# A change to a kernel

A Trainium2 kernel in Tile for eight cores. Each change is traced through the code before it is run; then its result is given, and at the end why.

## The inputs

From the reference program:

~~~python
D_MODEL = 1024
BATCH = 1
SEQ = 512
DEPTH = 2
DEC_BATCH = 1
DEC_SEQ = 512
PAST_LEN = 128
N_MIXERS = 2
EXPAND = 2
D_INNER = EXPAND * D_MODEL
N_HEADS = 8
DA_HEAD_DIM = D_INNER // (2 * N_HEADS)
DA_V_DIM = 2 * DA_HEAD_DIM
DA_QK_WIDTH = 2 * N_HEADS * DA_HEAD_DIM
DA_IN = 2 * DA_QK_WIDTH + 2 * D_INNER
ROPE_THETA = 10000.0
Q_BLOCK = 128
RET_QK_DIM = D_MODEL // N_HEADS
RET_V_DIM = D_INNER // N_HEADS
RET_QK_WIDTH = N_HEADS * RET_QK_DIM
RET_IN = 2 * RET_QK_WIDTH + 2 * D_INNER
RET_CHUNK = 128
RET_ROT_BASE = 10000.0
N_ATTN_LAYERS = (DEPTH + 1) // 2
N_RET_LAYERS = DEPTH // 2
NORM_EPS = 1e-6
SUBLN_EPS = 1e-5
kernel_name = "diffattn_retnet_bidir_encoder"
_drawn_inputs = setup_float32
def setup_float32(seed: int = 0) -> dict:
    key = jax.random.key(0)
    ks = jax.random.split(key, 16)
    f32 = jnp.float32
    base_decay = jnp.log(-jnp.log1p(-(2.0 ** (-5.0 - jnp.arange(N_HEADS, dtype=f32)))))
    return {
        "x_prompt": jax.random.normal(ks[0], (BATCH, SEQ, D_MODEL), f32),
        "x_sample": jax.random.normal(ks[1], (DEC_BATCH, DEC_SEQ, D_MODEL), f32),
        "norm_g": 1.0 + 0.02 * jax.random.normal(ks[2], (DEPTH, D_MODEL), f32),
        "da_w_in": jax.random.normal(ks[3], (N_ATTN_LAYERS, D_MODEL, DA_IN), f32) * D_MODEL ** -0.5,
        "da_lambda_q1": 0.1 * jax.random.normal(ks[4], (N_ATTN_LAYERS, DA_HEAD_DIM), f32),
        "da_lambda_k1": 0.1 * jax.random.normal(ks[5], (N_ATTN_LAYERS, DA_HEAD_DIM), f32),
        "da_lambda_q2": 0.1 * jax.random.normal(ks[6], (N_ATTN_LAYERS, DA_HEAD_DIM), f32),
        "da_lambda_k2": 0.1 * jax.random.normal(ks[7], (N_ATTN_LAYERS, DA_HEAD_DIM), f32),
        "da_subln_g": 1.0 + 0.02 * jax.random.normal(ks[8], (N_ATTN_LAYERS, DA_V_DIM), f32),
        "da_w_out": jax.random.normal(ks[9], (N_ATTN_LAYERS, D_INNER, D_MODEL), f32) * D_INNER ** -0.5,
        "ret_w_in": jax.random.normal(ks[10], (N_RET_LAYERS, D_MODEL, RET_IN), f32) * D_MODEL ** -0.5,
        "ret_decay_fwd": base_decay[None] + 0.1 * jax.random.normal(ks[11], (N_RET_LAYERS, N_HEADS), f32),
        "ret_decay_bwd": base_decay[None] + 0.1 * jax.random.normal(ks[12], (N_RET_LAYERS, N_HEADS), f32),
        "ret_subln_g": 1.0 + 0.02 * jax.random.normal(ks[13], (N_RET_LAYERS, RET_V_DIM), f32),
        "ret_w_out": jax.random.normal(ks[14], (N_RET_LAYERS, D_INNER, D_MODEL), f32) * D_INNER ** -0.5,
        "final_norm_g": 1.0 + 0.02 * jax.random.normal(ks[15], (D_MODEL,), f32),
    }
def setup_float32(seed=0):
    import zlib
    import numpy as np
    out = dict(_drawn_inputs(seed))
    spreads = {}
    factors = {'da_lambda_q1': 6.61, 'da_subln_g': 5.263, 'ret_subln_g': 5.626, 'final_norm_g': 2.862}
    for name, (base, spread) in spreads.items():
        noise = np.random.default_rng([zlib.crc32(name.encode()), seed]).standard_normal(out[name].shape)
        drawn = base * np.exp(spread * noise) if base else spread * noise
        out[name] = __import__('jax').numpy.asarray(drawn.astype(out[name].dtype))
    for name, factor in factors.items():
        out[name] = (out[name] * factor).astype(out[name].dtype)
    return out
def setup_inputs():
    return {k: jnp.asarray(v).astype(jnp.bfloat16) for k, v in setup_float32(0).items()}
~~~

## The kernel

This version passes the check below. Parts that the changes do not touch are left out, as marked.

~~~python
import math
import numpy as np
import ml_dtypes
import concourse.bass as bass
from concourse import mybir
BF = mybir.dt.bfloat16
F32 = mybir.dt.float32
AF = mybir.ActivationFunctionType
ALU = mybir.AluOpType
AX = mybir.AxisListType
GROUPS = [list(range(8))]
S = 512
HD = 128
NORM_EPS = 1e-6
SUBLN_EPS = 1e-5
# ... lines 16 to 19 left out
def _tables():
    pos = np.arange(S, dtype=np.float32)
    inv0 = (10000.0 ** (-np.arange(0, HD, 2, dtype=np.float32) / HD)).astype(np.float32)
    inv1 = (1.0 / (10000.0 ** np.linspace(0.0, 1.0, HD // 2, dtype=np.float32))).astype(np.float32)
    out = []
    for inv in (inv0, inv1):
        ang = inv[:, None] * pos[None, :]
        c, s = np.cos(ang), np.sin(ang)
        out.append(np.concatenate([c, c], 0))
# ... lines 29 to 58 stand in the diff
        self.bufs, self.tasks, self.release, self.bias = bufs, {}, {}, 0.0
    def add(self, name, eng, dur, fn, deps=(), acq=(), rel=(), at=0.0, prio=0.0, use=()):
        assert name not in self.tasks, name
        self.tasks[name] = (fn, list(deps))
    def emit(self):
        names, done = list(self.tasks), set()
        assert sorted(ORDER) == list(range(len(names)))
        for i in ORDER:
            fn, deps = self.tasks[names[i]]
            assert done.issuperset(deps), names[i]
            fn()
            done.add(names[i])
def kernel(tc, ins, outs):
    nc = tc.nc
    from contextlib import ExitStack
    with ExitStack() as ctx:
        const = ctx.enter_context(tc.sbuf_pool(name="const", bufs=1))
        wts = ctx.enter_context(tc.sbuf_pool(name="wts", bufs=1))
        act = ctx.enter_context(tc.sbuf_pool(name="act", bufs=1))
        wk = ctx.enter_context(tc.sbuf_pool(name="wk", bufs=2))
        ps = ctx.enter_context(tc.psum_pool(name="ps", bufs=1))
# ... lines 80 to 97 left out
        warm = const.tile([128, 1], F32, name="warm")
        nc.vector.memset(warm[:], 0.0)
        nc.scalar.activation(warm[:], warm[:], AF.Exp)
        w1 = wts.tile([128, 8, 1024], BF, name="w1")
# ... lines 102 to 115 left out
        pair = const.tile([128, 2, 128], F32, name="pair")
# ... lines 117 to 175 left out
        P = Plan(dict(s=4, mm=2, t=2, pre=4, rt1=2, rt2=2, e=2, a=2, og=4, th=2, xn=2))
# ... lines 177 to 190 left out
        G = {}
        def t_slot():
            return ps.tile([128, 512], BF, name="tp", tag="t", bufs=2)[:]
        def send_slot(l, s, qb, ft):
            if s == 0:
                n = f"oT{l}0"
                if n not in G:
                    G[n] = act.tile([128, 8, 2, 64], BF, name=n, tag="oT0")
                return G[n][:, 2 * qb:2 * qb + 2, ft, :]
            g, r = qb // 2, qb % 2 * 4
# ... lines 201 to 203 left out
                return G["oT01"][:, r:r + 4, ft, g * 32:g * 32 + 32]
            if f"oT11{g}" not in G:
                G[f"oT11{g}"] = act.tile([128, 8, 2, 32], BF, name=f"oT11{g}")
            return G[f"oT11{g}"][:, r:r + 4, ft, :]
        def o_slot():
# ... lines 209 to 219 stand in the diff
        def f():
            nc.vector.tensor_copy(gT32[:], G["gp"][:, 0:8])
        P.add("gT32", "DVE", 0.08, f, ["gp"], rel=["gp"])
        def f():
            lprod = const.tile([128, 2, 128], F32, name="lprod")
            nc.vector.tensor_tensor(lprod[:], lq[:, 0:4:2, :], lq[:, 1:4:2, :], ALU.mult)
            lsum = const.tile([128, 2], F32, name="lsum")
            nc.vector.tensor_reduce(lsum[:], lprod[:], AX.X, ALU.add)
            G["lsum"] = lsum
            nc.vector.tensor_scalar(sg[:, 0, :], sgT[:, 0, :], 0.5 * (1.0 - LAMBDA_INIT), None, ALU.mult)
            nc.vector.tensor_scalar(sg[:, 1, :], sgT[:, 1, :], 0.5, None, ALU.mult)
        P.add("lam0", "DVE", 0.9, f, at=18.0)
        def f():
            lexp = const.tile([128, 2], F32, name="lexp")
            nc.scalar.activation(lexp[:], G["lsum"][:], AF.Exp)
            G["lexp"] = lexp
        P.add("lam1", "ACT", 0.1, f, ["lam0"])
        def f():
            lexp = G["lexp"]
            nc.vector.tensor_scalar(nlam[:], lexp[:, 1:2], lexp[:, 0:1], -LAMBDA_INIT, ALU.subtract, ALU.add)
# ... lines 240 to 242 left out
                def f(i=i, two=two):
                    nc.gpsimd.tensor_copy(
                        w2p[:, :, i, two, :],
                        W["w2qk"][:, :, i * 128:(i + 1) * 128].rearrange("p k (j two) -> p k two j", two=2)[:, :, two, :])
# ... lines 247 to 250 left out
        def f():
            nc.gpsimd.iota(it, [[1, 896]], base=-384, channel_multiplier=-1, allow_small_or_imprecise_dtypes=True)
        P.add("iota", "POOL", 0.85, f, at=4.0, prio=-50)
        def f():
            dexp = const.tile([128, 2], F32, name="dexp")
            nc.scalar.activation(dexp[:], dec[:], AF.Exp)
            G["dexp"] = dexp
        P.add("dexp", "ACT", 0.1, f, at=18.0)
        def f():
            dneg = const.tile([128, 1], F32, name="dneg")
            nc.vector.tensor_scalar(dneg[:], G["dexp"][:, 0:1], -1.0, None, ALU.mult)
            nc.vector.tensor_scalar(dp, it, 0.0, dneg[:], ALU.max, ALU.mult)
        P.add("dp0", "DVE", 0.7, f, ["dexp", "iota"], at=24.0)
        def f():
            nc.vector.tensor_scalar(it, it, 0.0, G["dexp"][:, 1:2], ALU.min, ALU.mult)
        P.add("dp1", "DVE", 0.6, f, ["dp0"])
        def f():
            nc.gpsimd.tensor_tensor(dp, dp, it, ALU.add)
        P.add("dp2", "POOL", 2.0, f, ["dp1"], at=24.0)
        def f():
            kbias = const.tile([128, 1], F32, name="kbias")
            nc.vector.memset(kbias[:], -0.5 * math.log(HD))
            nc.scalar.activation(dtab[:], dp, AF.Exp, bias=kbias[:])
        P.add("dtab", "ACT", 1.0, f, ["dp2"])
        def none():
            pass
        def loading(name, dep, durs, at=0.0):
            prev = [dep] if dep else []
            for i, d in enumerate(durs):
# ... lines 280 to 313 stand in the diff
        tabr = act.tile([128, 2, 512], BF, name="tabr")
        for i in range(4):
            at = (4.2, 3.4, 5.0, 5.6)[i]
            for part, lo, hi, tag in (("a", 0, NA, "s"), ("b", NA, 8, "mm")):
                def f(i=i, part=part, lo=lo, hi=hi, tag=tag):
                    tp = ps.tile([128, hi - lo, 128], BF, name="xtp", tag=tag, bufs=P.bufs[tag])
# ... lines 320 to 322 left out
                P.add(f"xT{part}{i}", "PE", 0.1 * (hi - lo), f, at=at, acq=[(tag, f"xtp{part}{i}")], prio=20 - i)
            def f(i=i):
                nc.vector.tensor_tensor(hTa[:, :, i * 128:(i + 1) * 128], G[f"xtpa{i}"][:],
                                        gT[:, 0, 0:NA].unsqueeze(2).to_broadcast([128, NA, 128]), ALU.mult)
            P.add(f"xa{i}", "DVE", 0.73, f, [f"xTa{i}", "gT"], rel=[f"xtpa{i}"])
            def f(i=i):
                for k in range(NA, 8):
                    nc.scalar.activation(hTb[:, k - NA, i * 128:(i + 1) * 128], G[f"xtpb{i}"][:, k - NA, :], AF.Copy,
                                         scale=gT32[:, k:k + 1])
            P.add(f"xb{i}", "ACT", 0.75, f, [f"xTb{i}", "gT32"], rel=[f"xtpb{i}"])
            def f(i=i):
                acc = dss[:, i:i + 1]
                sq = wk.tile([128, 1024], BF, name=f"dsq{i}", tag="e")
                if i < 3:
                    nc.scalar.activation(sq[:], xt[:, i, :], AF.Square, accum_out=acc)
                else:
                    nc.vector.scalar_tensor_tensor(sq[:], xt[:, i, :], 1.0, xt[:, i, :], ALU.mult, ALU.mult,
                                                   accum_out=acc)
            P.add(f"xss{i}", "ACT" if i < 3 else "DVE", 1.1, f, [], at=at, prio=-20)
        def f():
            nc.vector.tensor_scalar(xms[:], dss[:], 1.0 / 1024, NORM_EPS, ALU.mult, ALU.add)
        P.add("xms", "DVE", 0.07, f, [f"xss{i}" for i in range(4)])
        def f():
# ... lines 346 to 354 stand in the diff
        diag = act.tile([128, 4, 128], F32, name="diag", tag="aT0")
        def f():
            for i in range(4):
                nc.vector.tensor_scalar(diag[:, i, :], ident32[:], xr[:, 0, i:i + 1], None, ALU.mult)
        P.add("diag", "DVE", 0.8, f, ["xpow"])
        def f():
            rb = ps.tile([128, 512], F32, name="rb", tag="s", bufs=4)
            for i in range(4):
                nc.tensor.matmul(rb[:, i * 128:(i + 1) * 128], ones[:], diag[:, i, :], start=True, stop=True)
            G["rb"] = rb
        P.add("rb", "PE", 1.0, f, ["diag"], acq=[("s", "rb")])
        def f():
            nc.vector.tensor_tensor(tabr[:], tab[:, 0:2, :], G["rb"][:].unsqueeze(1).to_broadcast([128, 2, 512]), ALU.mult)
        P.add("tabr", "DVE", 1.15, f, ["rb"], rel=["rb"], at=10.5)
        def hk(l, s, k):
            if l == 0 and s == 0:
                return hTa[:, k, :] if k < NA else hTb[:, k - NA, :]
            return st[s]["hT"][:, k, :]
        def rstd_tasks(k, src, deps, at=0.0, pm=0, width=512, use=()):
            def f():
                sq = wk.tile([128, width], BF, name=f"sq{width}")
                G["ss" + k] = wk.tile([128, 1], F32, name="ss")
                nc.scalar.activation(sq[:], src(), AF.Square, accum_out=G["ss" + k][:])
            P.add("ss" + k, "ACT", 0.1 + width / 930, f, deps, at=at, use=use)
            def f():
                mp = ps.tile([128, 1], F32, name="mp", tag="t", bufs=2)[:]
                nc.tensor.matmul(mp, pair[:, pm, :], G["ss" + k][:], start=True, stop=True)
                G["mp" + k] = mp
            P.add("mp" + k, "PE", 0.05, f, ["ss" + k], acq=[("t", "mp" + k)])
            def f():
                G["ms" + k] = wk.tile([128, 1], F32, name="ms")
                nc.vector.tensor_scalar(G["ms" + k][:], G["mp" + k], 1.0 / 1024, NORM_EPS, ALU.mult, ALU.add)
            P.add("ms" + k, "DVE", 0.07, f, ["mp" + k], rel=["mp" + k])
            def f():
                G["r" + k] = wk.tile([128, 1], F32, name="rstd")
                rsqrt(G["r" + k][:], G["ms" + k][:])
            P.add("r" + k, "POOL", 0.5, f, ["ms" + k])
        def gather(l, s, src, deps, open_deps, follow=None, at=0.0):
            k = f"{l}{s}"
            rstd_tasks(k, src, deps, at)
            def f():
                xn = wk.tile([128, 512], BF, name="xn")
                nc.vector.tensor_scalar(xn[:], src(), G["r" + k][:], None, ALU.mult)
                G["xn" + k] = xn
# ... lines 399 to 405 left out
            P.add("tp" + k, "PE", 0.35, f, ["xn" + k], acq=[("t", "tp" + k)], rel=["xn" + k])
            def f():
                hs = act.tile([128, 2, 4, 64], BF, name=f"hs{k}", tag=f"hs{s}")
                G["hs" + k] = hs
                for hf in range(2):
                    nc.vector.tensor_tensor(
                        hs[:, hf], G["tp" + k][:, :, hf, :],
                        gT[:, l, hf * 4:(hf + 1) * 4].unsqueeze(2).to_broadcast([128, 4, 64]), ALU.mult)
            P.add("hs" + k, "DVE", 0.7, f, ["tp" + k, "gT"], rel=["tp" + k])
            def dst():
                st[s]["hT"] = act.tile([128, 8, 512], BF, name=f"hT{k}", tag=f"hT{s}")
                return st[s]["hT"][:]
            def src2():
                h = G["hs" + k][:].rearrange("p a b c -> p (a b) c")
                if s == 0:
# ... lines 421 to 428 stand in the diff
                def f(c=c):
                    if c == 0:
                        G[name] = make()
                    for out, lhs, rhs, first, final in steps[c:c + chunk]:
                        nc.tensor.matmul(out(), lhs(), rhs(), start=first, stop=final)
                d = list(deps) if c == 0 else [f"{name}.{c - chunk}"]
                P.add(f"{name}.{c}" if c + chunk < n else name, "PE", dur * chunk, f, d,
                      acq=[("mm", name)] if c == 0 else [], at=at)
        def mm_tile():
            return ps.tile([128, 512], F32, name="mm", tag="mm", bufs=2)
        def head_proj(n, l, s, lhs, deps, at=0.0):
            proj_tasks(n, [(lambda: G[n][:], lambda k=k: lhs(k), lambda k=k: hk(l, s, k), k == 0, k == 7)
                           for k in range(8)], mm_tile, deps, 0.262, at)
        def token_proj(n, l, s, j, w, c0, deps, at=0.0):
            proj_tasks(n, [(lambda i=i: G[n][:, i % 2 * 256:i % 2 * 256 + 256],
                            lambda i=i, k=k: hk(l, s, k)[:, i * 128:(i + 1) * 128],
                            lambda k=k: w()[:, k, c0:c0 + 256], k == 0, k == 7)
                           for i in (2 * j, 2 * j + 1) for k in range(8)], mm_tile, deps, 0.131, at, chunk=8)
        def vg(l, s, j, w, cv, cg, deps, at=0.0):
# ... lines 448 to 453 left out
            def f():
                if "v" + str(l) not in st[s]:
                    st[s]["v" + str(l)] = act.tile([128, 4, 256], BF, name=f"v{l}{s}", tag=f"v{s}")
# ... lines 457 to 473 left out
            def f():
                if "g" + str(l) not in st[s]:
                    st[s]["g" + str(l)] = act.tile([128, 4, 256], BF, name=f"g{l}{s}", tag=f"g{s}")
                nc.vector.scalar_tensor_tensor(
                    st[s]["g" + str(l)][:, two, :], G["th" + k][:], 1.0,
                    G["gp" + k][:].rearrange("p (a b) -> p a b", a=2), ALU.add, ALU.mult)
            P.add("g" + k, "DVE", 0.66, f, ["th" + k], rel=["gp" + k, "th" + k])
        def rope(k, dst, t0, eng, get_tab, deps, fin):
            def f():
                G["rt1" + k] = wk.tile([128, 512], BF, name="rt1")
                (nc.gpsimd if eng == "POOL" else nc.vector).tensor_tensor(
                    G["rt1" + k][:], G["pre" + k][:], get_tab()[:, t0, :], ALU.mult)
            P.add("rt1" + k, eng, 1.05 if eng == "POOL" else 0.34, f, deps, acq=[("rt1", "rt1" + k)], rel=["pre" + k])
            def f():
                t2 = wk.tile([128, 512], BF, name="rt2")
                G["rt2" + k] = t2
                for a, b in ((0, 64), (64, 0)):
                    nc.vector.tensor_tensor(t2[a:a + 64], G["pre" + k][b:b + 64], get_tab()[b:b + 64, t0 + 1, :], ALU.mult)
            P.add("rt2" + k, "DVE", 0.68, f, deps, acq=[("rt2", "rt2" + k)], rel=["pre" + k])
# ... lines 493 to 513 stand in the diff
                                               ALU.mult, ALU.mult)
            P.add("og" + k, "DVE", 0.36, f, ["or" + k, f"g{l}{s}{qb // 2}"], acq=[("og", "og" + k)], rel=["o" + k])
            def f():
                tp = t_slot()[:, 0:256].rearrange("p (a b) -> p a b", a=2)
                for ft in range(2):
                    nc.tensor.transpose(tp[:, ft, :], G["og" + k][:, ft * 128:(ft + 1) * 128], ident[:])
                G["otp" + k] = tp
            P.add("otp" + k, "PE", 0.16, f, ["og" + k], acq=[("t", "otp" + k)], rel=["og" + k])
            def f():
                for ft in range(2):
                    nc.scalar.activation(send_slot(l, s, qb, ft), G["otp" + k][:, ft, :].rearrange(
                        "p (a b) -> p a b", a=2 if s == 0 else 4), AF.Copy, scale=sg[:, l, ft:ft + 1])
            P.add("oT" + k, "ACT", 0.5, f, ["otp" + k, "lam0"], rel=["otp" + k])
        def o_tile():
            return o_slot()
        def av(l, s, qb, deps):
            k = f"{l}{s}{qb}"
            def f():
                G["o" + k] = o_tile()
                for kb in range(4):
# ... lines 534 to 540 stand in the diff
                G[f"oR{l}{s}{x}"] = act.tile([128, 8, 2 * n], BF, name=f"oR{l}{s}{x}", tag=f"oR{s}{x}")
                return G[f"oR{l}{s}{x}"][:]
# ... lines 543 to 550 stand in the diff
            k, Q = f"{l}{s}{x}", 128 // n
            C = 1024 // Q
            dur = 0.262 * 512 / 512 * (C / 512)
            def add(name, f, d, deps, first):
                P.add(name, "PE", d, f, deps, acq=[(tag, "y" + k)] if first else [], at=at)
            def f():
                G["y" + k] = ps.tile([128, C], F32, name="y", tag=tag, bufs=P.bufs[tag])
                for part in range(2):
                    for q in range(Q):
                        hf, c0 = q * C // 512, q * C % 512
                        nc.tensor.matmul(G["y" + k][q * n:(q + 1) * n, :],
# ... lines 562 to 568 stand in the diff
                        G["y" + k] = ps.tile([128, C], F32, name="y", tag=tag, bufs=P.bufs[tag])
                    oR = G[f"oR{k}"]
                    for kt in range(p * 4, p * 4 + 4):
                        for q in range(Q):
                            nc.tensor.matmul(G["y" + k][q * n:(q + 1) * n, :], oR[:, kt // 2, kt % 2 * n:kt % 2 * n + n],
                                             wo()[:, kt, q * C:(q + 1) * C], start=(kt == 0 and not res), stop=(kt == 15))
                add(f"y{k}" if p == 3 else f"y{k}.{p}", f, 4 * dur,
                    [f"a2a{k}", "ld_wo1" if l == 0 else "ld_wo2"] + ([f"yr{k}"] if res else []) if p == 0 else [f"y{k}.{p - 1}"], p == 0 and not res)
        def residual(s, xres):
            k = f"0{s}"
            def f():
                xn = act.tile([128, 512], F32, name=f"x{k}n")
                nc.vector.tensor_tensor(xn[:], G["y" + k][:], xres(), ALU.add)
                G["x" + k] = xn
            P.add("x" + k, "DVE", 0.66, f, ["y" + k], rel=["y" + k])
            def f():
                G[f"xhi{s}"] = act.tile([128, 512], BF, name=f"xhi{s}")
                nc.gpsimd.tensor_copy(G[f"xhi{s}"][:], G["x" + k][:])
            P.add(f"xhi{s}", "POOL", 0.6, f, ["xn1" + str(s)])
            def f():
                G[f"xlo{s}"] = act.tile([128, 512], BF, name=f"xlo{s}")
                nc.gpsimd.tensor_tensor(G[f"xlo{s}"][:], G["x" + k][:], G[f"xhi{s}"][:], ALU.subtract)
            P.add(f"xlo{s}", "POOL", 1.1, f, [f"xhi{s}"])
        def layer0(s, deps):
            for h in range(2):
                for i in range(2):
# ... lines 595 to 598 left out
                    def f(i=i, n=n, k=k):
                        G["pre" + k] = wk.tile([128, 512], BF, name="pre", bufs=4)
                        nc.scalar.activation(G["pre" + k][:], G[n][:], AF.Copy, scale=HD ** -0.5 if i == 0 else 1.0)
                    P.add("e" + n, "ACT", 0.5, f, [n], rel=[n], acq=[("pre", "pre" + k)])
                    def dst(i=i, h=h):
                        if "qk"[i] not in st[s]:
                            st[s]["qk"[i]] = act.tile([128, 2, 512], BF, name=f"qk{i}{s}", tag=f"qk{i}{s}")
                        return st[s]["qk"[i]][:, h, :]
# ... lines 607 to 610 left out
            for qb in range(4):
                k = f"0{s}{qb}"
                for h in range(2):
                    def f(qb=qb, h=h, k=k):
                        G[f"sc{k}{h}"] = ps.tile([128, 512], F32, name="sc", tag="s", bufs=4)
                        nc.tensor.matmul(G[f"sc{k}{h}"][:], st[s]["q"][:, h, qb * 128:(qb + 1) * 128],
                                         st[s]["k"][:, h, :], start=True, stop=True)
# ... lines 618 to 624 left out
                    P.add(f"nm{k}{h}", "DVE", 0.6, f, [f"sc{k}{h}"] + ([f"nm{k}0"] if h else []),
                          acq=[("e", "e" + k)] if h == 0 else [], use=[f"sc{k}{h}"])
                    def f(qb=qb, h=h, k=k):
                        nc.scalar.activation(G["e" + k][:, h, :], G[f"sc{k}{h}"][:], AF.Exp,
                                             bias=G["nm" + k][:, h:h + 1], accum_out=G["sm" + k][:, h:h + 1])
# ... lines 630 to 641 left out
                def f(qb=qb, k=k):
                    es = wk.tile([128, 1], F32, name="es", bufs=4)
                    sm = G["sm" + k]
                    nc.vector.tensor_scalar(es[:], sm[:, 0:1], sm[:, 0:1], xr[:, 3, qb:qb + 1] if s == 0 else SUBLN_EPS,
                                            ALU.mult, ALU.mult)
                    G["es" + k] = es
                P.add("es" + k, "DVE", 0.07, f, ["mix" + k] + (["xr23"] if s == 0 else []), rel=["e" + k])
                def f(qb=qb, k=k):
# ... lines 650 to 653 left out
                P.add("atp" + k, "PE", 0.32, f, ["mix" + k], acq=[("t", "atp" + k)], rel=["a" + k])
                def f(qb=qb, k=k):
                    if qb == 0:
                        st[s]["aT0"] = act.tile([128, 4, 512], BF, name=f"aT{s}", tag=f"aT{s}")
                    nc.scalar.copy(st[s]["aT0"][:, :, qb * 128:(qb + 1) * 128], G["atp" + k])
# ... lines 659 to 665 stand in the diff
                k = f"{s}2{i}"
                n = "rq" + k
                head_proj(n, 1, s, lambda kt, i=i: w2p[:, kt, i, :, :].rearrange("p a b -> p (a b)"), deps + W2P)
                def f(i=i, n=n, k=k):
                    G["pre" + k] = wk.tile([128, 512], BF, name="pre", bufs=4)
                    nc.scalar.activation(G["pre" + k][:], G[n][:], AF.Copy)
                P.add("e" + n, "ACT", 0.5, f, [n], rel=[n], acq=[("pre", "pre" + k)])
                def dst(i=i):
                    if "r" not in st[s]:
                        st[s]["r"] = act.tile([128, 2, 512], BF, name=f"rqk{s}", tag=f"qk0{s}")
                    return st[s]["r"][:, i, :]
                rope(k, dst, 2, "DVE", lambda: tab, ["e" + n], "rope" + k)
            for j in range(2):
                vg(1, s, j, lambda: W["w2vg"], 0, 256, deps + ["ld_w2vg"])
            for kb in range(4):
                k = f"1{s}{kb}"
                def f(kb=kb, k=k):
                    r = st[s]["r"]
                    G["rsc" + k] = ps.tile([128, 512], F32, name="rsc", tag="s", bufs=4)
                    nc.tensor.matmul(G["rsc" + k][:], r[:, 1, kb * 128:(kb + 1) * 128], r[:, 0, :], start=True, stop=True)
                P.add("rsc" + k, "PE", 0.262, f, [f"rope{s}20", f"rope{s}21"], acq=[("s", "rsc" + k)])
                def f(kb=kb, k=k):
                    if kb == 0:
                        st[s]["aT1"] = act.tile([128, 4, 512], BF, name=f"pT{s}", tag=f"aT{s}")
                    t0 = 384 - 128 * kb
                    nc.vector.tensor_tensor(st[s]["aT1"][:, kb, :], G["rsc" + k][:], dtab[:, t0:t0 + 512], ALU.mult)
# ... lines 692 to 699 stand in the diff
            C = 1024 // Q
            rstd_tasks("f" + k, lambda: G["y" + k][:], ["y" + k], pm=0 if g is None else 1, width=C, use=["y" + k])
            def f():
                G["yb" + k] = wk.tile([128, C], BF, name=f"yb{C}")
                nc.vector.scalar_tensor_tensor(G["yb" + k][:], G["y" + k][:], G["rf" + k][:],
# ... lines 705 to 736 stand in the diff
        gather(0, 1, lambda: xs[1][:], [], [], loads_a, at=12.5)
        P.bias = B1
        layer0(1, ["ag01"])
        P.bias = B0
        a2a(0, 0, ["v001"], lambda t: loads_b(t, 0))
# ... lines 742 to 744 left out
        P.bias = B1
        a2a(0, 1, ["v011"])
        outproj(0, 1, lambda: wo1)
        residual(1, lambda: xs[1][:])
        gather(1, 1, lambda: G["x01"][:], ["x01"], ["y01"])
        P.bias = B0
        layer1(0)
        P.bias = B1
        layer1(1)
# ... lines 754 to 764 stand in the diff
~~~

## The check

Each version is built for the chip and then run in the instruction-level simulator with its race detector on. The run must end, and the outputs must be finite and agree with the reference within bounds. A version can fail by a data race, a semaphore race, a deadlock, NaN or inf, wrong values, a read of memory that it has not written, or a refusal by the build. The simulator fills memory that was never written with NaN and refuses most reads of bytes that still belong to an earlier tile. Tile gives a tile its slot at its first write; tiles of one tag take their slots in the order in which the code first writes them, while other ready work may be reordered; a deadlock over slots is found when the kernel is built.

## Change 1, to the kernel above

~~~diff
--- before.py
+++ after.py
@@ -29,30 +29,29 @@
         out.append(np.concatenate([s, -s], 0))
     return np.stack(out, 1).astype(ml_dtypes.bfloat16)
 ORDER = [
-    181, 182, 183, 0, 2, 1, 21, 25, 22, 10, 23, 17, 16, 20, 26, 18, 24, 31, 35, 19, 27, 33, 29, 32, 28, 34, 30, 68,
-    74, 36, 38, 37, 75, 39, 40, 69, 76, 174, 41, 70, 86, 42, 87, 43, 71, 78, 80, 88, 77, 72, 44, 81, 79, 73, 11, 90,
-    101, 82, 45, 89, 84, 140, 106, 102, 141, 46, 107, 142, 157, 123, 3, 175, 104, 99, 176, 83, 108, 177, 91, 100, 4,
-    85, 5, 178, 143, 105, 103, 179, 109, 144, 92, 180, 145, 93, 110, 184, 293, 185, 146, 111, 94, 96, 112, 148, 95,
-    147, 113, 158, 114, 47, 97, 186, 294, 48, 124, 295, 49, 159, 187, 98, 125, 12, 188, 115, 13, 50, 149, 160, 189,
-    126, 14, 161, 116, 127, 150, 162, 51, 193, 191, 128, 163, 190, 151, 199, 117, 52, 15, 129, 165, 200, 166, 152,
-    130, 164, 53, 118, 153, 192, 131, 201, 167, 119, 154, 132, 194, 202, 203, 168, 54, 120, 133, 169, 195, 204, 170,
-    155, 121, 134, 196, 197, 205, 156, 55, 135, 171, 122, 206, 136, 198, 6, 137, 225, 8, 56, 207, 138, 172, 226, 7,
-    259, 139, 276, 260, 9, 242, 173, 218, 208, 209, 227, 57, 261, 219, 296, 58, 210, 297, 262, 222, 228, 263, 59,
-    211, 298, 60, 229, 264, 299, 230, 265, 61, 300, 231, 301, 62, 266, 232, 233, 243, 302, 234, 277, 244, 212, 63,
-    303, 313, 278, 267, 306, 245, 279, 314, 215, 246, 315, 307, 268, 235, 308, 280, 309, 247, 213, 281, 310, 248,
-    304, 311, 236, 214, 305, 312, 250, 249, 216, 282, 269, 316, 319, 251, 317, 220, 270, 237, 283, 217, 238, 252,
-    271, 239, 284, 272, 253, 221, 285, 254, 255, 320, 64, 318, 286, 321, 223, 256, 240, 364, 287, 224, 241, 288, 65,
-    273, 257, 289, 351, 258, 290, 274, 291, 365, 275, 66, 292, 352, 322, 368, 323, 345, 353, 67, 324, 354, 346, 355,
-    356, 325, 347, 349, 326, 348, 350, 327, 371, 328, 372, 377, 329, 339, 373, 340, 375, 341, 357, 378, 332, 376,
-    333, 358, 334, 374, 335, 366, 336, 361, 330, 337, 331, 400, 338, 379, 401, 342, 393, 380, 469, 402, 343, 367,
-    403, 394, 381, 382, 395, 359, 396, 369, 370, 360, 470, 404, 344, 471, 397, 386, 362, 405, 398, 387, 407, 363,
-    399, 388, 383, 406, 389, 426, 390, 384, 391, 408, 385, 392, 427, 472, 409, 473, 411, 428, 430, 474, 410, 412,
-    413, 414, 475, 415, 476, 416, 417, 477, 418, 439, 433, 437, 434, 429, 440, 478, 431, 485, 438, 486, 487, 432,
-    479, 419, 480, 481, 420, 482, 483, 421, 484, 423, 488, 435, 492, 422, 489, 436, 441, 424, 448, 442, 425, 462,
-    449, 443, 455, 444, 493, 463, 450, 490, 494, 451, 456, 445, 491, 464, 452, 446, 465, 457, 447, 453, 458, 466,
-    454, 459, 467, 495, 468, 498, 460, 496, 504, 461, 499, 497, 500, 505, 501, 506, 514, 502, 507, 515, 503, 516,
-    508, 521, 509, 522, 510, 523, 511, 512, 524, 525, 513, 517, 526, 531, 518, 527, 528, 529, 532, 530, 519, 533,
-    520, 534, 535, 536, 537,
+    178, 179, 0, 180, 1, 2, 3, 22, 26, 23, 11, 24, 17, 25, 18, 19, 27, 20, 33, 29, 32, 35, 28, 36, 30, 34, 31, 81,
+    21, 82, 37, 38, 75, 83, 40, 41, 76, 39, 171, 42, 77, 172, 87, 173, 43, 174, 88, 44, 175, 79, 176, 89, 84, 69,
+    78, 177, 45, 70, 80, 181, 85, 184, 12, 100, 71, 48, 4, 46, 101, 86, 5, 73, 49, 102, 6, 47, 104, 72, 90, 74, 103,
+    287, 91, 288, 50, 289, 92, 139, 105, 107, 140, 142, 110, 95, 108, 141, 182, 143, 109, 123, 111, 96, 144, 106,
+    112, 155, 145, 158, 98, 93, 51, 183, 113, 147, 94, 99, 52, 126, 97, 114, 115, 146, 13, 185, 116, 156, 53, 148,
+    191, 124, 157, 159, 125, 186, 127, 54, 160, 14, 117, 187, 161, 15, 149, 128, 55, 197, 150, 189, 118, 198, 162,
+    129, 188, 16, 56, 163, 192, 119, 164, 190, 10, 130, 199, 120, 57, 165, 151, 193, 201, 7, 121, 131, 166, 195,
+    203, 194, 122, 132, 152, 58, 204, 200, 196, 59, 153, 9, 271, 60, 205, 202, 133, 167, 272, 154, 209, 206, 134,
+    168, 273, 207, 169, 135, 223, 170, 218, 208, 8, 136, 224, 137, 226, 138, 274, 227, 242, 225, 219, 290, 275, 293,
+    291, 228, 239, 61, 276, 210, 292, 229, 221, 258, 213, 255, 222, 231, 62, 294, 230, 277, 232, 295, 278, 63, 256,
+    296, 240, 257, 259, 297, 241, 64, 243, 260, 279, 298, 308, 244, 216, 309, 261, 280, 310, 217, 301, 245, 302,
+    263, 220, 211, 264, 303, 246, 262, 304, 281, 305, 233, 282, 299, 306, 234, 265, 283, 307, 235, 247, 266, 212,
+    284, 311, 248, 314, 312, 315, 267, 285, 300, 249, 214, 268, 286, 269, 215, 250, 270, 236, 251, 237, 316, 65,
+    252, 238, 313, 317, 253, 357, 254, 318, 66, 358, 321, 362, 360, 319, 361, 363, 67, 320, 322, 366, 68, 323, 324,
+    325, 355, 326, 336, 337, 338, 356, 329, 330, 349, 359, 331, 332, 350, 333, 327, 334, 351, 328, 343, 335, 353,
+    344, 339, 342, 340, 459, 352, 354, 364, 345, 347, 365, 346, 348, 460, 367, 341, 461, 375, 369, 368, 407, 370,
+    415, 376, 408, 416, 409, 411, 413, 418, 410, 412, 373, 371, 419, 414, 374, 401, 372, 417, 383, 402, 384, 385,
+    395, 403, 386, 389, 396, 404, 387, 405, 377, 390, 397, 388, 420, 391, 406, 378, 398, 392, 427, 379, 433, 428,
+    393, 431, 394, 399, 421, 380, 400, 432, 434, 381, 429, 424, 422, 430, 382, 462, 441, 465, 463, 505, 435, 442,
+    506, 453, 464, 507, 436, 443, 423, 454, 437, 444, 455, 438, 445, 447, 425, 446, 439, 466, 426, 448, 467, 440,
+    456, 449, 508, 457, 450, 468, 509, 458, 510, 469, 451, 470, 452, 511, 479, 471, 512, 480, 513, 492, 472, 481,
+    473, 474, 482, 483, 475, 493, 484, 514, 494, 515, 485, 495, 486, 487, 496, 488, 497, 517, 498, 499, 500, 518,
+    516, 501, 476, 520, 523, 521, 519, 489, 477, 522, 502, 503, 478, 490, 504, 491,
 ]
 class Plan:
     def __init__(self, bufs):
@@ -209,11 +208,18 @@
             return ps.tile([128, 256], F32, name="o", tag="s", bufs=4)[:]
         def rsqrt(dst, src):
             nc.gpsimd.tensor_tensor(dst, src, mhalf[:, 0:src.shape[1]], ALU.pow)
+        zeros = const.tile([128, 512], BF, name="zeros")
+        nc.vector.memset(zeros[:], 0.0)
+        def f():
+            z = ps.tile([128, 512], F32, name="z", tag="s", bufs=P.bufs["s"])
+            for i in range(6):
+                nc.tensor.matmul(z[:], zeros[:, 0:128], zeros[:], start=True, stop=True)
+        P.add("warm", "PE", 2.6, f, at=0.4, acq=[("s", "z")], rel=["z"], prio=90)
         def f():
             gp = t_slot()[:, 0:16]
             nc.tensor.transpose(gp, grow[:], ident[0:16, 0:16])
             G["gp"] = gp
-        P.add("gp", "PE", 0.1, f, at=2.6, acq=[("t", "gp")], prio=50)
+        P.add("gp", "PE", 0.1, f, at=2.6, acq=[("t", "gp")], prio=60)
         def f():
             nc.vector.tensor_copy(gT[:].rearrange("p l k -> p (l k)"), G["gp"])
         P.add("gT", "DVE", 0.08, f, ["gp"])
@@ -280,34 +286,31 @@
                 n = name if i == len(durs) - 1 else f"{name}.{i}"
                 P.add(n, "NET", d, none, prev, at=at, prio=100.0)
                 prev = [n]
-        class Exchange:
-            def __init__(self, s, out):
-                self.out = out
-                self.cm = tc.collective(replica_groups=GROUPS, shared_outs=[out], sems=1, stream=f"s{str(s)[0]}")
-                self.cc = self.cm.__enter__()
-            def send(self, *pairs, **how):
-                inc = sum(self.cc.remote_dma_broadcast_einops(dst, src, remote_sem=self.cc.sems[0], **how)
-                          for dst, src in pairs)
-                self.cc.wait_inc(self.cc.sems[0], inc, acquire=[self.out])
-                self.cm.__exit__(None, None, None)
-                return self.cc.last_trigger
-        last = [None]
-        def exchange(kind, l, s, open_deps, send_deps, dst, src, how, wire, follow=None):
-            k = f"{l}{s}"
-            od = list(open_deps) + ([last[0]] if last[0] else [])
-            def f():
-                G[kind + k] = Exchange(s, dst())
-            P.add(f"{kind}_open{k}", "POOL", 0.1, f, od)
-            def f():
-                t = G[kind + k].send(*src(), **how)
-                if follow:
-                    follow(t)
-            P.add(f"{kind}_rdy{k}", "NET", 0.05, none, [f"{kind}_open{k}"])
-            P.add(f"{kind}_rdx{k}", "X", 0.8, none, [f"{kind}_rdy{k}"])
-            P.add(f"{kind}_send{k}", "POOL", 0.15, f, list(send_deps) + [f"{kind}_rdx{k}"])
-            P.add(f"{kind}_wire{k}", "NET", wire, none, [f"{kind}_send{k}"])
-            P.add(f"{kind}{k}", "X", 0.5, none, [f"{kind}_wire{k}"])
-            last[0] = f"{kind}_send{k}"
+        last = []
+        def exchange(group, stream, open_deps, parts):
+            def f():
+                bufs = [p["dst"]() for p in parts]
+                cm = tc.collective(replica_groups=GROUPS, shared_outs=bufs, sems=len(parts), stream=stream)
+                G[group] = (cm, cm.__enter__(), bufs)
+            P.add(f"{group}_open", "POOL", 0.1, f, list(open_deps) + last)
+            P.add(f"{group}_rdy", "NET", 0.05, none, [f"{group}_open"])
+            P.add(f"{group}_rdx", "X", 0.8, none, [f"{group}_rdy"])
+            for i, p in enumerate(parts):
+                def f(i=i, p=p):
+                    cm, cc, bufs = G[group]
+                    inc = sum(cc.remote_dma_broadcast_einops(dst, src, remote_sem=cc.sems[i], **p["how"])
+                              for dst, src in p["src"]())
+                    cc.wait_inc(cc.sems[i], inc, acquire=[bufs[i]])
+                    if p.get("follow"):
+                        p["follow"](cc.last_trigger)
+                k = p["name"]
+                P.add(f"{k}_send", "POOL", 0.15, f, list(p["deps"]) + [f"{group}_rdx"])
+                P.add(f"{k}_wire", "NET", p["wire"], none, [f"{k}_send"])
+                P.add(k, "X", 0.5, none, [f"{k}_wire"])
+            def f():
+                G[group][0].__exit__(None, None, None)
+            P.add(f"{group}_close", "POOL", 0.01, f, [p["name"] + "_send" for p in parts])
+            last[:] = [f"{group}_close"]
         xr = const.tile([128, 4, 4], F32, name="xr")
         xms = const.tile([128, 4], F32, name="xms")
         dss = const.tile([128, 4], F32, name="dss")
@@ -346,9 +349,9 @@
             rsqrt(xr[:, 0, :], xms[:])
         P.add("xpow", "POOL", 1.0, f, ["xms"])
         def f():
-            nc.vector.tensor_scalar(xr[:, 2, :], xms[:], 1.0 / 256, None, ALU.mult)
+            nc.vector.scalar_tensor_tensor(xr[:, 2, :], xms[:], 1.0 / 16, xr[:, 0, :], ALU.mult, ALU.mult)
             nc.vector.tensor_scalar(xr[:, 3, :], xms[:], SUBLN_EPS, None, ALU.mult)
-        P.add("xr23", "DVE", 0.14, f, ["xms"])
+        P.add("xr23", "DVE", 0.14, f, ["xpow"])
         def f():
             nc.vector.tensor_scalar(xr[:, 1, :], xr[:, 0, :], 0.5, None, ALU.mult)
         P.add("xr1", "DVE", 0.07, f, ["xpow"])
@@ -421,8 +424,9 @@
                     return [(st[s]["hT"][:].rearrange("p k (r t) -> p k r t", r=8), h)]
                 return [(st[s]["hT"][:, :, g * 256:(g + 1) * 256].rearrange("p k (r t) -> p k r t", r=8),
                          h[:, :, g * 32:(g + 1) * 32]) for g in range(2)]
-            exchange("ag", l, s, open_deps, ["hs" + k], dst, src2,
-                     dict(repeat="R p k t -> S p k R t"), 2.91, follow)
+            exchange("g_ag" + k, f"s{s}", open_deps, [dict(
+                name="ag" + k, wire=2.91, dst=dst, src=src2, how=dict(repeat="R p k t -> S p k R t"),
+                deps=["hs" + k], follow=follow)])
         def proj_tasks(name, steps, make, deps, dur, at=0.0, chunk=4):
             n = len(steps)
             for c in range(0, n, chunk):
@@ -493,21 +497,17 @@
             def f():
                 nc.vector.tensor_tensor(dst(), G["rt1" + k][:], G["rt2" + k][:], ALU.add)
             P.add(fin, "DVE", 0.34, f, ["rt1" + k, "rt2" + k], rel=["rt1" + k, "rt2" + k])
-        def gate_tasks(l, s, qb, eps, div, extra):
+        def gate_tasks(l, s, qb, eps, root, extra):
             k = f"{l}{s}{qb}"
             def f():
                 sq = wk.tile([128, 256], BF, name="osq")
-                G["oss" + k] = wk.tile([128, 1], F32, name="oss")
-                nc.scalar.activation(sq[:], G["o" + k], AF.Square, accum_out=G["oss" + k][:])
-            P.add("oss" + k, "ACT", 0.45, f, ["o" + k], use=["o" + k])
-            def f():
-                G["oms" + k] = wk.tile([128, 1], F32, name="oms")
-                nc.vector.tensor_scalar(G["oms" + k][:], G["oss" + k][:], div(), eps(), ALU.mult, ALU.add)
-            P.add("oms" + k, "DVE", 0.07, f, ["oss" + k] + extra)
+                G["oss" + k] = wk.tile([128, 1], F32, name="oss", bufs=4)
+                nc.scalar.activation(sq[:], G["o" + k], AF.Square, scale=root(), accum_out=G["oss" + k][:])
+            P.add("oss" + k, "ACT", 0.45, f, ["o" + k] + extra, use=["o" + k])
             def f():
                 G["or" + k] = wk.tile([128, 1], F32, name="orstd", bufs=4)
-                rsqrt(G["or" + k][:], G["oms" + k][:])
-            P.add("or" + k, "POOL", 0.5, f, ["oms" + k])
+                nc.gpsimd.tensor_scalar(G["or" + k][:], G["oss" + k][:], eps(), -0.5, ALU.add, ALU.pow)
+            P.add("or" + k, "POOL", 0.5, f, ["oss" + k] + extra)
             def f():
                 G["og" + k] = wk.tile([128, 256], BF, name="og", bufs=4)
                 nc.vector.scalar_tensor_tensor(G["og" + k][:], G["o" + k], G["or" + k][:], st[s][f"g{l}"][:, qb, :],
@@ -534,7 +534,7 @@
                     nc.tensor.matmul(G["o" + k], st[s][f"aT{l}"][:, kb, qb * 128:(qb + 1) * 128], st[s][f"v{l}"][:, kb, :],
                                      start=(kb == 0), stop=(kb == 3))
             P.add("o" + k, "PE", 0.56, f, deps + [f"v{l}{s}{i}" for i in range(2)], acq=[("s", "o" + k)])
-        def a2a(l, s, open_deps, follow=None, g=None):
+        def a2a_part(l, s, follow=None, g=None):
             x = "" if g is None else str(g)
             n = 64 if g is None else 32
             def dst():
@@ -543,8 +543,10 @@
             def src():
                 return [(G[f"oR{l}{s}{x}"][:], G[f"oT{l}{s}{x}"][:].rearrange("p s a b -> p s (a b)"))]
             qbs = range(4) if g is None else (2 * g, 2 * g + 1)
-            exchange("a2a", l, f"{s}{x}", open_deps, [f"oT{l}{s}{qb}" for qb in qbs], dst, src,
-                     dict(rearrange="R P S F -> S P R F"), 0.73 if g is None else 0.36, follow)
+            return dict(name=f"a2a{l}{s}{x}", wire=0.73 if g is None else 0.36, dst=dst, src=src,
+                        how=dict(rearrange="R P S F -> S P R F"), deps=[f"oT{l}{s}{qb}" for qb in qbs], follow=follow)
+        def a2a(l, s, open_deps, follow=None):
+            exchange(f"g_a2a{l}{s}", f"s{s}", open_deps, [a2a_part(l, s, follow)])
         def outproj(l, s, wo, at=0.0, g=None, res=None, tag="mm"):
             x = "" if g is None else str(g)
             n = 64 if g is None else 32
@@ -562,7 +564,7 @@
                                          ident[:, hf * 64 + (g or 0) * 32:hf * 64 + (g or 0) * 32 + n],
                                          res[part]()[:, c0:c0 + C], start=(part == 0), stop=False)
             if res:
-                add(f"yr{k}", f, 2 * dur, [f"xlo{s}", f"a2a_send{k}"], True)
+                add(f"yr{k}", f, 2 * dur, [f"xlo{s}", f"a2a{k}_send"], True)
             for p in range(4):
                 def f(p=p):
                     if p == 0 and not res:
@@ -659,7 +661,7 @@
                 P.add("aT" + k, "ACT", 0.5, f, ["atp" + k] + ([f"aT0{s}0"] if qb else []), rel=["atp" + k])
                 av(0, s, qb, ["aT" + k])
                 gate_tasks(0, s, qb, lambda k=k: G["es" + k][:],
-                           lambda qb=qb: xr[:, 2, qb:qb + 1] if s == 0 else 1.0 / 256, ["es" + k])
+                           lambda qb=qb: xr[:, 2, qb:qb + 1] if s == 0 else 1.0 / 16, ["es" + k])
         def layer1(s):
             deps = [f"ag1{s}"]
             for i in range(2):
@@ -692,8 +694,8 @@
                 P.add("pT" + k, "DVE", 0.66, f, ["rsc" + k, "dtab"] + ([f"pT1{s}0"] if kb else []), rel=["rsc" + k])
             for qb in range(4):
                 av(1, s, qb, [f"pT1{s}{kb}" for kb in range(4)])
-                gate_tasks(1, s, qb, lambda: SUBLN_EPS, lambda: 1.0 / 256, [])
-        def final(s, open_deps, g=None):
+                gate_tasks(1, s, qb, lambda: SUBLN_EPS, lambda: 1.0 / 16, [])
+        def final(s, g=None):
             x = "" if g is None else str(g)
             n = 64 if g is None else 32
             k, Q = f"1{s}{x}", 128 // n
@@ -705,32 +707,30 @@
                                                (gf if g is None else gf4)[:], ALU.mult, ALU.mult)
             P.add("yb" + k, "DVE", 0.05 + C / 840, f, ["rf" + k], rel=["y" + k])
             def dst():
-                if g is None or g == 0:
-                    G[f"ya{s}"] = act.tile([128, 2, 8, 256], BF, name=f"ya{s}", tag=f"hT{s}")
-                if g is None:
-                    G["ya" + k] = G[f"ya{s}"][:].rearrange("p a r c -> p (a r c)").rearrange("p (r c) -> p r c", r=8)
-                else:
-                    G["ya" + k] = G[f"ya{s}"][:, g]
+                if "ya" not in G:
+                    G["ya"] = wts.tile([128, 8192], BF, name="ya", tag="w1")
+                o = s * 4096 + (g or 0) * 2048
+                G["ya" + k] = G["ya"][:, o:o + 8 * C].rearrange("p (r c) -> p r c", r=8)
                 return G["ya" + k]
-            exchange("fin", 2, f"{s}{x}", open_deps, ["yb" + k], dst,
-                     lambda: [(G["ya" + k], G["yb" + k][:])], dict(repeat="R p f -> S p R f"), 2.91 if g is None else 1.46)
             def f():
                 for q in range(Q):
-                    eng = nc.sync if q % 2 == 0 else nc.scalar
-                    if g is None:
-                        o = outs[s][0, :, q * C:(q + 1) * C].rearrange("(r t) c -> t r c", r=8)
-                    else:
-                        o = outs[s][0, g * 256:(g + 1) * 256, q * C:(q + 1) * C].rearrange("(r t) c -> t r c", r=8)
-                    eng.dma_start(out=o, in_=G["ya" + k][q * n:(q + 1) * n, :, :])
-            P.add("store" + k, "OUT", 3.2 if g is None else 1.7, f, [f"fin2{s}{x}"])
+                    eng = nc.scalar if q % 2 and g == 1 else nc.sync
+                    rows = outs[s][0, :, :] if g is None else outs[s][0, g * 256:(g + 1) * 256, :]
+                    eng.dma_start(out=rows[:, q * C:(q + 1) * C].rearrange("(r t) c -> t r c", r=8),
+                                  in_=G["ya" + k][q * n:(q + 1) * n, :, :])
+            P.add("store" + k, "X", 1.4, f, ["fin" + k])
+            P.add("stored" + k, "NET", 3.2 if g is None else 1.7, none, ["store" + k])
+            P.add("end" + k, "X", 2.0, none, ["stored" + k])
+            return dict(name="fin" + k, wire=2.91 if g is None else 1.46, dst=dst, src=lambda: [(G["ya" + k], G["yb" + k][:])],
+                        how=dict(repeat="R p f -> S p R f"), deps=["yb" + k])
         B0, B1 = 0.0, 0.0
         loading("ld_wo1a", None, [1.59] * 4, at=15.1)
-        loading("ld_wo1", "ag_send01", [0.2, 0.2] + [1.59] * 4)
+        loading("ld_wo1", "ag01_send", [0.2, 0.2] + [1.59] * 4)
         loading("ld_w2qk", "ld_wo1", [1.46, 1.46])
         loading("ld_w2vg", "ld_w2qk", [1.56, 1.59])
         loading("ld_rest", "ld_w2vg", [0.8, 0.4, 0.3])
-        loading("ld_wo2a", "a2a_send00", [1.59] * 4)
-        loading("ld_wo2", "ag_send10", [1.59] * 4)
+        loading("ld_wo2a", "a2a00_send", [1.59] * 4)
+        loading("ld_wo2", "ag10_send", [1.59] * 4)
         P.bias = B0
         layer0(0, [f"x{c}{i}" for c in "ab" for i in range(4)])
         P.bias = B0 + 20.0
@@ -754,11 +754,10 @@
         P.bias = B0
         a2a(1, 0, ["v101"])
         outproj(1, 0, lambda: W["wo2"], res=(lambda: G["xhi0"], lambda: G["xlo0"]), tag="s")
-        final(0, ["v111", "vp111", "gp111"])
+        ends = [final(0)]
         P.bias = B1
-        a2a(1, 1, ["v111"], g=0)
-        a2a(1, 1, ["v111"], g=1)
         for g in range(2):
             outproj(1, 1, lambda: W["wo2"], g=g, res=(lambda: G["xhi1"], lambda: G["xlo1"]), tag="s")
-            final(1, ["v111", "vp111", "gp111"], g)
+            ends.append(final(1, g))
+        exchange("g_tail", "s1", [], [a2a_part(1, 1, g=0), a2a_part(1, 1, g=1)] + ends)
         P.emit()
~~~

### Trace

1. The hunks, in diff order.
 - `ORDER`: a new emission list.
 - `zeros` (SBUF, [128,512] BF) and a task `warm` that writes a PSUM tile `z` of tag `s`. `gp` changes only its priority.
 - `Exchange` is replaced by `exchange(group, stream, open_deps, parts)`, with one semaphore per part and a separate close task.
 - `xr[:,2,:]` holds a new quantity, and `xr23` depends on `xpow`.
 - `ag` goes through the new call. `gate_tasks` loses `oms`, with `oss` at 4 buffers.
 - `a2a` is split into `a2a_part` and `a2a`. `yr` and the loads use renamed dependencies.
 - `final` returns a part, places `ya` under tag `w1` of `wts`, and splits its store into three tasks.
 - A last group `g_tail` holds five parts.

2. Does `ORDER` fit the task list? `emit` asserts `sorted(ORDER) == list(range(len(names)))`. The old list ran 0..537, which is 538 tasks.
 - `warm` adds 1. Dropping `oms` removes 2 layers x 2 s x 4 qb = 16.
 - The old exchanges were 3 `ag`, 5 `a2a` and 3 `fin`, at 6 tasks each: 66. The new ones are 7 groups x 4 plus 11 parts x 3 = 61, so -5.
 - Stores go from 1 to 3 tasks, three times: +6.
 The total is 538+1-16-5+6 = 524, and the largest new index is 523. The count agrees.

3. Do the dependencies in `emit` hold at the tail? Counting back, `g_tail` takes 505..523: open 505, rdy 506, rdx 507, then sends at 508, 511, 514, 517, 520 and close at 523. `final(1,1)` ends at 504, with yb111 = 501 and store 502. `final(1,0)` has yb 488 and store 489. `final(0)` has yb 475 and store 476. Group `a2a10` is 459..465, with close at 465.
 - The list reads `462, 441, 465, 463, 505`, so the earlier close precedes the tail's open.
 - 475 comes before 514, 488 before 517, and 501 before 520.
 - 516 comes before 476, 519 before 489, and 522 before 502.
 - Close 523 follows all five sends (520 is just before it).
 The names also resolve: `a2a110_send`, `a2a10_send`, `ag01_send`, `ag10_send` and `a2a00_send` are all built from `f"{k}_send"`.

4. `warm`: who writes `zeros`, and does anybody read `z`? `nc.vector.memset(zeros[:], 0.0)` is traced before any task is emitted, so the matmul's read is ordered behind it. Output [128,512] F32 is 2 KiB, one bank. The operands are BF from SBUF, with a 128-wide stationary side. Six matmuls with `start=True` overwrite one bank, and all are on TensorE, where the Trainium skill's PSUM page says writes land in issue order. `z` has no reader, so its slot is released once the matmuls finish. The next `s` tiles (xtpa, rb) start their own groups and do not read zeros left behind. SBUF growth is 1 KiB.

5. Norm arithmetic. Before: `oms = oss*div + eps`, with div = ms/256 or 1/256. Now the activation squares `root*o`, giving root²·Σo². For s=1 and layer 1, root = 1/16 and root² = 1/256. For layer 0, s=0, `xr[:,2] = (ms * 1/16) * xr[:,0]` with `xr[:,0] = ms^-0.5`, so root = sqrt(ms)/16 and root² = ms/256. Then `tensor_scalar(oss, eps, -0.5, add, pow)` is (oss+eps)^-0.5, what `rsqrt(oms)` gave. The values are the same.

6. Is xr column 2 written before ACT reads it? `oss` now carries `extra` = `["es"+k]`, and `es` for s=0 carries `xr23`, which depends on `xpow`, the writer of `xr[:,0,:]`. The emission order is therefore write, then read, and Tile adds the semaphore. In layer 1 the scale is an immediate, so no such read exists.

7. Legality of the new operands. ScalarE's page of the Trainium skill allows scale as a per-partition pointer operand; `xr[:, 2, qb:qb+1]` is [128,1] F32. The Pool `tensor_scalar` takes SBUF `oss`, an SBUF `es` pointer or immediate, and -0.5. Pool touches no PSUM here, and `ALU.pow` already runs on Pool in `rsqrt`. `oss` now stays live until Pool reads it; with 4 slots, the fifth write waits for the first `or`, which needs nothing newer. `es` has its reader moved from DVE to Pool, also with 4 slots and the same chain.

8. Address check on `ya`. For s=0, n=64, Q=2, C=512: o=0, width 4096. For s=1, n=32, Q=4, C=256: g=0 takes 4096..6143 and g=1 takes 6144..8191. The three ranges are disjoint and fill 8192. `w1` is [128,8,1024] BF, 16384 bytes per partition, and `ya` is 8192x2 = 16384, so the slot does not grow. The store reads partitions q*n..(q+1)*n with r=8 and C columns, matching the 8C width.

9. Can `ya` collide with `w1`, or form a cycle? Tile must wait for every accessor of `w1`. Its name marks the layer-0 weights; layer 1 reads `w2p`, `W["w2vg"]` and `W["wo2"]` by name. Layer-0 projections need only `ag01`, never the tail, so the open waits on work already able to finish. The lines that allocate `W` are left out. By the printed shapes `wo2` spans kt 0..15 x 1024, twice `w1`'s size. Nothing printed puts it under `w1`.

10. Could the five-part group wait on itself? `fin110` needs y110, which needs a2a110, whose send, `wait_inc` on `sems[0]` and acquire of `bufs[0]` are all emitted at 508. The order 508, 511, 514, 517, 520 has each producer ahead of its consumer, and every core runs the same order. Each part has its own semaphore `cc.sems[i]`, so an early `fin10` increment from a peer cannot satisfy the a2a wait. A peer sends only after the opens, which acquire all five buffers.

11. Does dropping the `v111, vp111, gp111` open dependencies expose a buffer? Those guarded the hT tags that `ya` used; `ya` no longer lives there. The `oR10` and `oR11` tags serve only the two halves. `follow` now runs before `__exit__`, but after the send and `wait_inc`. How `last_trigger` is set inside the collective is not in the printed lines.

12. Weighing. The task count, tail order, arithmetic and addresses close. The riskiest new access is the remote write into `ya` over `w1`'s slot, closed by `shared_outs=bufs` at an open whose slot wait rests on layer-0 readers only. What remains uncertain is the builder's view of a five-semaphore collective and the Pool `add, pow` form. The forecast is a pass.

Verdict before the run: it passes the check (chance of passing: 77 in 100).

### Result

The version was refused by the build.

~~~text
AssertionError: tensor_scalar on nc.gpsimd: op0=add and op1=pow must each be one of bypass, add, subtract, mult, max, min, is_equal, is_gt, is_ge, is_le, is_lt, the Pool engine's TENSOR_SCALAR op set (neuron-cc: NCC_IXCG966 "Instruction engine check failed (Pool)"; a bit-vector op pair is a Vector-engine-only form there, NCC_IBIR766). not_equal and the bit-vector ops run on nc.vector.tensor_scalar; divide, pow, mod and abs_max on neither engine's tensor_scalar
~~~

## Trying a fix

The message refuses a `tensor_scalar` on `nc.gpsimd` with op0=add and op1=pow: add is in the Pool engine's TENSOR_SCALAR set, pow is not. Change 1 brings that pair in with the `or` task of `gate_tasks`, where `eps(), -0.5, ALU.add, ALU.pow` replaces the task `oms` and the call of `rsqrt`. Step 7 of the trace argued from `rsqrt`, but `rsqrt` is a `tensor_tensor` against `mhalf`, another instruction. The message excludes pow from the Vector engine's `tensor_scalar` too, so moving the line does not help. A repair has to supply (oss+eps)^-0.5 in legal forms. An add by `tensor_scalar` and then `rsqrt`, both inside the same task, keep the task count, `ORDER` and the removal of `oms`. No other printed line calls `nc.gpsimd.tensor_scalar`.

~~~diff
--- before.py
+++ after.py
@@ -507,5 +507,6 @@
             def f():
                 G["or" + k] = wk.tile([128, 1], F32, name="orstd", bufs=4)
-                nc.gpsimd.tensor_scalar(G["or" + k][:], G["oss" + k][:], eps(), -0.5, ALU.add, ALU.pow)
+                nc.gpsimd.tensor_scalar(G["or" + k][:], G["oss" + k][:], eps(), None, ALU.add)
+                rsqrt(G["or" + k][:], G["or" + k][:])
             P.add("or" + k, "POOL", 0.5, f, ["oss" + k] + extra)
             def f():
~~~

The add is named in the message's set, and `rsqrt` is the form that the passing kernel used. The power runs in place on the [128,1] `orstd` tile, on the same partitions, and Tile orders the pair. No tile, slot or task is added, and the value is unchanged. The remaining risk is a fault that the early refusal hid: the five-semaphore group, `ya` in the slot of `w1`, or the new `ORDER`. A pass is more likely than not. Chance of passing: 76 in 100.

The patched version passed the check.

The run confirms that the build accepts the add alone and the power through `rsqrt`, and that the rest of change 1 passes with them; the patched version was not run on a chip. The patch cures the fault for the check and computes the same value. It gives up the single fused Pool instruction: two now run, the second on the first's result. The add could also stand on `nc.vector`, as the dropped `oms` task had it.

## Why change 1 failed

An op is legal per instruction and engine, not per engine alone: the build checks each op of a two-op `tensor_scalar` against that instruction's own set, and the message is the source of that set. Before the change the scale and the epsilon went through the Vector engine with `ALU.mult, ALU.add`, and the power was taken by a Pool `tensor_tensor` with a tensor of exponents, so no `tensor_scalar` carried a power.

On a chip. The build refuses this version, so no program exists and nothing reaches a chip.

The trace in hindsight. Step 7 went wrong. It says "`ALU.pow` already runs on Pool in `rsqrt`" and takes that as leave for the fused form. But `rsqrt` reads `nc.gpsimd.tensor_tensor(dst, src, mhalf[:, 0:src.shape[1]], ALU.pow)`, with a tensor of exponents where an immediate -0.5 would be simpler. That detour, and the lack of any `tensor_scalar` with `pow` in the printed kernel, was the sign on the page that the form needed its own check. Step 12 did list "the Pool `add, pow` form" as uncertain, yet still forecast a pass.

Two smaller points. Step 10 says a peer's send follows opens that "acquire all five buffers"; the printed open only passes them as `shared_outs=bufs`, and what it does with them is not printed. The `acquire=` argument stands in `wait_inc`, which by default only declares a count and holds no engine. Step 9 says that layer-0 projections "need only `ag01`"; that holds for `layer0(1, ["ag01"])`, while `layer0(0, ...)` depends on the `xa` and `xb` tasks. Neither needs the tail. The counts of step 2 (538, 61 against 66, 524) hold, and the patched version adds no task to them.

To carry over. When a change moves an op into another instruction, as in fusing two instructions into one `tensor_scalar`, check each op against the set for that instruction on that engine; the same op being accepted in a `tensor_tensor` on that engine does not show it.
